# A change to a kernel

A Trainium2 kernel in raw Bass. Each change is traced through the code before it is run; then its result is given, and at the end why.

## The inputs

From the reference program:

~~~python
D_MODEL = 1024
BATCH = 1
SEQ = 256
DEPTH = 1
CHUNK = 64
EPS = 1e-6
GLA_HEADS = 4
GLA_DK = 64
GLA_DV = 128
GLA_GATE_RANK = 16
GLA_GATE_TAU = 16.0
GLA_GATE_BIAS_INIT = 2.0
ATT_HEADS = 8
ATT_DH = 64
N_BACK_CHUNKS = 8
BAND_CHUNKS = N_BACK_CHUNKS + 1
REL_CLIP = 256
MASK_VALUE = -1e30
N_EXPERTS = 32
TOP_K = 4
D_FF = D_MODEL
SWIGLU_ALPHA = 1.702
SWIGLU_LIMIT = 7.0
MOE_BLOCK = 256
GLA_QK_W = GLA_HEADS * GLA_DK
GLA_V_W = GLA_HEADS * GLA_DV
ATT_W = ATT_HEADS * ATT_DH
MIX_W = GLA_V_W + ATT_W
IN_SIZES = (GLA_QK_W, GLA_QK_W, GLA_V_W, GLA_GATE_RANK, GLA_V_W, ATT_W, ATT_W, ATT_W)
IN_W = sum(IN_SIZES)
IN_SPLITS = [int(s) for s in np.cumsum(IN_SIZES)[:-1]]
kernel_name = "hybrid_gla_bandattn_moe_block"
_drawn_inputs = setup_inputs
def setup_inputs(seed: int = 0) -> dict:
    key = jax.random.key(seed)
    ks = jax.random.split(key, 17)
    f32 = jnp.float32
    L, D = DEPTH, D_MODEL
    nrm = lambda k, shape, s: jax.random.normal(k, shape, f32) * s
    return {
        "x": nrm(ks[0], (BATCH, SEQ, D), 1.0),
        "norm1_g": 1.0 + nrm(ks[1], (L, D), 0.02),
        "w_in": nrm(ks[2], (L, D, IN_W), D ** -0.5),
        "gla_gate_up": nrm(ks[3], (L, GLA_GATE_RANK, GLA_QK_W), GLA_GATE_RANK ** -0.5),
        "gla_gate_bias": GLA_GATE_BIAS_INIT + nrm(ks[4], (L, GLA_QK_W), 0.1),
        "gla_norm_g": 1.0 + nrm(ks[5], (L, GLA_DV), 0.02),
        "q_norm_g": 1.0 + nrm(ks[6], (L, ATT_DH), 0.02),
        "k_norm_g": 1.0 + nrm(ks[7], (L, ATT_DH), 0.02),
        "rel_bias": nrm(ks[8], (L, ATT_HEADS, 2 * REL_CLIP + 1), 0.3),
        "w_out": nrm(ks[9], (L, MIX_W, D), MIX_W ** -0.5),
        "norm2_g": 1.0 + nrm(ks[10], (L, D), 0.02),
        "router_w": nrm(ks[11], (L, D, N_EXPERTS), D ** -0.5),
        "router_b": nrm(ks[12], (L, N_EXPERTS), 0.01),
        "moe_w_in": nrm(ks[13], (L, N_EXPERTS, D, 2 * D_FF), D ** -0.5),
        "moe_b_in": nrm(ks[14], (L, N_EXPERTS, 2 * D_FF), 0.01),
        "moe_w_out": nrm(ks[15], (L, N_EXPERTS, D_FF, D), D_FF ** -0.5),
        "moe_b_out": nrm(ks[16], (L, N_EXPERTS, D), 0.01),
    }
def setup_inputs(seed=0):
    import zlib
    import numpy as np
    out = dict(_drawn_inputs(seed))
    spreads = {}
    factors = {'q_norm_g': 3.012,
     'k_norm_g': 8.0,
     'moe_b_in': 8.0,
     'moe_b_out': 8.0,
     'gla_norm_g': 2.912,
     'router_b': 2.815}
    for name, (base, spread) in spreads.items():
        noise = np.random.default_rng([zlib.crc32(name.encode()), seed]).standard_normal(out[name].shape)
        drawn = base * np.exp(spread * noise) if base else spread * noise
        out[name] = __import__('jax').numpy.asarray(drawn.astype(out[name].dtype))
    for name, factor in factors.items():
        out[name] = (out[name] * factor).astype(out[name].dtype)
    return out
~~~

## The kernel

This version passes the check below. Parts that the changes do not touch are left out, as marked.

~~~python
from contextlib import ExitStack
import concourse.bass as bass
from concourse import mybir
P = 128
D = 1024
S = 256
T = S // P
CHUNK = 64
NCH = S // CHUNK
KD = D // P
EPS = 1e-6
GH, GDK, GDV, GRANK, GTAU = 4, 64, 128, 16, 16.0
AH, ADH = 8, 64
REL_CLIP = 256
MASK_VALUE = -1e30
NE, TOPK, F = 32, 4, 1024
ALPHA, LIMIT = 1.702, 7.0
GROUP = 512
UNITS = 4
SPLITS = 3
AQ, AK, AV, GQK, GV, OG = range(6)
GROUP_COL = (1552, 2064, 2576, 0, 512, 1040)
LR_COL = 1024
SLOTS = 64
ROUNDS = S // SLOTS
PAIRS = 2
EPI = 2 * PAIRS
ITERS = NE // EPI
CHUNK_F = 2048
RING = 16
JOB_CHUNKS = 2 * KD + KD
ITER_CHUNKS = PAIRS * JOB_CHUNKS
EXTRA = 4
FIRST_EXTRA = RING - EXTRA
F32 = mybir.dt.float32
F32R = mybir.dt.float32r
# ... lines 37 to 39 left out
ALU = mybir.AluOpType
ACT = mybir.ActivationFunctionType
AX = mybir.AxisListType.X
def build(nc, x, norm1_g, w_in, gla_gate_up, gla_gate_bias, gla_norm_g, q_norm_g, k_norm_g,
          rel_bias, w_out, norm2_g, router_w, router_b, moe_w_in, moe_b_in, moe_w_out,
          moe_b_out, out):
    with ExitStack() as ctx:
        def sb(name, shape, dt=F32):
            return ctx.enter_context(nc.sbuf_tensor(name, shape, dt))
        def sem(name):
            return ctx.enter_context(nc.semaphore(name))
        with nc.sbuf_tensor("split_parts", [P, 5 * CHUNK_F], F32R) as split_parts:
            parts = split_parts[:, :]
        ring = sb("ring", [P, RING, CHUNK_F])
        acc = sb("acc", [P, T, D])
        area = sb("area", [P, 15104])
        bias_parts = sb("bias_parts", [P, 3 * D], BF16)
        ident = sb("ident", [P, P])
        later = sb("later", [P, P])
        before = sb("before", [P, P])
# ... lines 60 to 63 left out
        expert_iota = sb("expert_iota", [P, NE])
        expert_diff = sb("expert_diff", [P, P])
        pair_first = sb("pair_first", [P, NE // 2])
        gains = sb("gains", [P, 19])
        w_router = sb("w_router", [P, KD, NE])
        b_router = sb("b_router", [P, NE])
        stat = sb("stat", [P, 128])
        gates = sb("gates", [P, T, NE])
# ... lines 72 to 79 left out
        def part(base, off, *dims):
            n = 1
            for d in dims:
                n *= d
            v = base[:, off:off + n]
            if len(dims) == 1:
                return v
            names = "abc"[:len(dims)]
            return v.rearrange("p (%s) -> p %s" % (" ".join(names), " ".join(names)),
                               **{c: d for c, d in zip(names, dims)})
        def split_part(off, *dims):
            return part(parts, off, *dims)
# ... lines 92 to 108 left out
        w_lr = part(area, o + 6400, KD, GRANK)
        gate_up = area[0:GRANK + 1, o + 6528:o + 6784]
        params = part(area, o + 6784, P)
        spare = ring[:, :, :].rearrange("p s f -> p (s f)")
        A0 = 6 * CHUNK_F
        scores = [part(spare, A0, AH, P), part(spare, A0 + 1024, AH, S)]
        probT = [part(spare, A0 + 3072, AH, S), part(spare, A0 + 5120, AH, P)]
        rel = [part(spare, A0 + 6144, AH, P), part(spare, A0 + 7168, AH, S)]
        att_qT = part(spare, A0 + 9216, AH // 2, S)
        att_kT = part(spare, A0 + 10240, AH // 2, S)
        square = part(spare, A0 + 11264, 2 * GROUP)
        b_in_raw = part(spare, 5 * CHUNK_F, 2 * D)
        b_out_raw = part(area, o + 4096, D)
        bias_rest = part(area, o + 5120, D)
        w_buf = [part(spare, (12 + 2 * (g % 2)) * CHUNK_F, KD, GROUP) for g in range(6)]
        w_out_sb = part(spare, 12 * CHUNK_F, KD, D)
        extra = [part(area, at, CHUNK_F) for at in (2048, 0, 11264, 9216)]
        glu_c = part(area, 0, 2, GROUP)
        sig = part(area, 1024, 2, GROUP)
        lin_c = part(area, 2048, 2, GROUP)
        act_t = part(area, 3072, 2, GROUP)
        h2_parts = [part(area, 4096 + 1024 * i, 1024).bitcast(BF16).rearrange("p (t d) -> p t d", t=T)
                    for i in range(3)]
# ... lines 132 to 138 left out
        pick = [part(area, 13632 + 128 * i, 128).bitcast(BF16).rearrange("p (t s) -> p t s", t=T)
                for i in range(PAIRS)]
# ... lines 141 to 145 left out
        bank = [ctx.enter_context(nc.psum_tensor(f"bank{i}", [P, 512], F32)) for i in range(8)]
        g1_in, g1_turned, g1_ready = map(sem, ("g1_in", "g1_turned", "g1_ready"))
        x_in0, params_in, small_in, rel_in, bias_in = map(sem, ("x_in0", "params_in", "small_in", "rel_in", "bias_in"))
# ... lines 149 to 156 left out
        pool_step, ident_ready, consts_ready, bias_split = map(sem, ("pool_step", "ident_ready", "consts_ready", "bias_split"))
# ... lines 158 to 160 left out
        params_turned, gains_ready = map(sem, ("params_turned", "gains_ready"))
# ... lines 162 to 178 left out
        att_mixed, mix_psum, x1_ready = map(sem, ("att_mixed", "mix_psum", "x1_ready"))
        sq2, root2, rstd2 = map(sem, ("sq2", "root2", "rstd2"))
        part0_ready, rest_ready, part1_ready, h2_ready = map(
            sem, ("part0_ready", "rest_ready", "part1_ready", "h2_ready"))
# ... lines 183 to 191 left out
        hiddenT_psum, hiddenT_ready, gatherT_psum, gatherT_ready = map(
            sem, ("hiddenT_psum", "hiddenT_ready", "gatherT_psum", "gatherT_ready"))
        y_psum, y_ready, comb_psum, comb_added = map(sem, ("y_psum", "y_ready", "comb_psum", "comb_added"))
        G1, G2, GN, GQ, GK = 0, KD, 2 * KD, 2 * KD + 1, 2 * KD + 2
        block = ctx.enter_context(nc.Block())
        def flag_column(quad, rnd):
            return (rnd - 1) * ITERS + quad
        def all_rounds(eng, run, no_more=None):
# ... lines 200 to 223 left out
        def _(sp):
            for t in range(T):
                sp.dma_start(acc[:, t, :], x[0, t * P:(t + 1) * P, :]).then_inc(x_in[t], 16)
            def load_group(g):
                c = GROUP_COL[g]
                sp.dma_start(w_buf[g], w_in[0, :, c:c + GROUP].rearrange("(k p) n -> p k n", p=P))\
                    .then_inc(w_in_full[g], 16)
            def fill(buf, full, quad, c):
                job, r = divmod(c, JOB_CHUNKS)
                if r < 2 * KD:
                    k, e = divmod(r, 2)
                    src = moe_w_in[0, bass.ds(quad * EPI + 2 * job + e, 1), k * P:(k + 1) * P, :]
                    dst = buf.rearrange("p (a f) -> p a f", a=1)
                    src = src.rearrange("a p f -> p a f")
                else:
                    rows, e = divmod(r - 2 * KD, 2)
                    src = moe_w_out[0, bass.ds(quad * EPI + 2 * job + e, 1), 2 * P * rows:2 * P * (rows + 1), :]
                    src = src.rearrange("a (p b) d -> p a (b d)", b=2)
                    dst = buf.rearrange("p (a f) -> p a f", a=1)
                sp.dma_start(dst, src).then_inc(full, 16)
            def fill_ring(slot, quad, c):
                fill(ring[:, slot, :], ring_full[slot], quad, c)
            def fill_extra(i):
                fill(extra[i], extra_full[i], 0, FIRST_EXTRA + i)
            for i in range(4):
# ... lines 249 to 251 left out
                    .then_inc(w_first_full[i], 16)
            load_group(AK)
            sp.dma_start(params[8:16, :], norm2_g[0].rearrange("(k p) -> k p", p=P)).then_inc(params_in, 16)
            sp.dma_start(params[16:17, :], gla_norm_g).then_inc(params_in, 16)
            for row, g in ((17, q_norm_g), (18, k_norm_g)):
                for b in range(2):
                    sp.dma_start(params[row:row + 1, b * 64:b * 64 + 64], g).then_inc(params_in, 16)
            sp.dma_start(w_lr[:, :, :], w_in[0, :, LR_COL:LR_COL + GRANK].rearrange("(k p) n -> p k n", p=P))\
                .then_inc(small_in, 16)
# ... lines 261 to 270 left out
            for i in range(3):
                rows = slice(32 * i, 32 * i + 32)
                sp.dma_start(b_in_raw[rows, :], moe_b_in[0]).then_inc(bias_in, 16)
                sp.dma_start(b_out_raw[rows, :], moe_b_out[0]).then_inc(bias_in, 16)
            def load_w_out(b):
                sp.dma_start(w_out_sb[:, 4 * b:4 * b + 4, :],
                             w_out[0, b * 512:(b + 1) * 512, :].rearrange("(k p) n -> p k n", p=P))\
                    .then_inc(w_out_full[b], 16)
            for g in (AV, GQK, GV, OG):
                sp.wait_ge(w_low_ready, UNITS * (g - 1))
                load_group(g)
            sp.wait_ge(bias_split, 1)
            fill_ring(5, 0, 5)
            for b in range(2):
                sp.wait_ge(w_low_ready, UNITS * (GV + b + 1))
                load_w_out(b)
            sp.wait_ge(units_used, UNITS * 6)
            for slot in range(5):
                fill_ring(slot, 0, slot)
            sp.wait_ge(gla_summed, 2)
            sp.wait_ge(att_psum, 2)
            for slot in range(6, 12):
                fill_ring(slot, 0, slot)
            fill_extra(0)
            sp.wait_ge(glaT_psum, 2)
            fill_extra(2)
            sp.wait_ge(att_mixed, 1)
            for slot in range(14, RING):
                fill_ring(slot, 0, slot + RING)
            sp.wait_ge(mix_psum, 4)
            fill_extra(1)
            for slot in range(12, 14):
                fill_ring(slot, 0, slot + RING)
            sp.wait_ge(h2_ready, 2)
            fill_extra(3)
            def run(it, quad, rnd):
                first = isinstance(it, int)
                for c in range(RING if first else 0, ITER_CHUNKS):
                    if first and FIRST_EXTRA + RING <= c < 2 * RING:
                        continue
                    sp.wait_ge(chunks_used, it * ITER_CHUNKS + c - RING + 1)
                    fill_ring(c % RING, quad, c)
            def store(n):
                dh, t = divmod(n, 2)
                cols = slice(dh * GROUP, (dh + 1) * GROUP)
                sp.dma_start(out[0, t * P:(t + 1) * P, cols], acc[:, t, cols]).then_inc(out_stored, 16)
            def store_after_round_0():
                for n in range(4):
                    sp.wait_ge(comb_added, 4 * PAIRS * ITERS - 3 + n)
                    store(n)
# ... lines 321 to 329 left out
        def _(pool):
            steps = [0]
            def step(ins):
                steps[0] += 1
                ins.then_inc(pool_step, 1)
                pool.wait_ge(pool_step, steps[0])
# ... lines 336 to 363 left out
            for n in range(3):
# ... lines 365 to 370 left out
                if n < 2:
                    step(ins)
            ins.then_inc(bias_split, 1)
        @block.scalar
        def _(act):
            act.dma_start(params[0:8, :], norm1_g[0].rearrange("(k p) -> k p", p=P)).then_inc(g1_in, 16)
            units = [0]
            def high_parts(count):
                for n in range(units[0], units[0] + count):
                    g, i = divmod(n, UNITS)
                    act.wait_ge(w_in_full[g] if g else w_first_full[i], 16)
                    if n >= SPLITS:
                        act.wait_ge(units_used, n - SPLITS + 1)
                    act.activation(w_high[n % SPLITS], w_buf[g][:, 2 * i:2 * i + 2, :], ACT.Copy)\
                        .then_inc(w_high_ready, 1)
                units[0] += count
            def hT_high_part(n):
                half, t = divmod(n, 2)
                act.wait_ge(hT_written, n + 1)
                act.activation(hT_high[:, 4 * half:4 * half + 4, t * P:(t + 1) * P],
                               hT[:, 4 * half:4 * half + 4, t * P:(t + 1) * P], ACT.Copy)\
                    .then_inc(hT_high_ready, 1)
# ... lines 393 to 409 left out
            def project_out(g):
                act.wait_ge(units_used, UNITS * (g + 1))
                for t in range(T):
                    act.activation(proj[:, t, g * GROUP:(g + 1) * GROUP], bank[4 + 2 * (g % 2) + t][:, :],
                                   ACT.Copy, scale=stat[:, t:t + 1]).then_inc(proj_ready, 1)
            def squares(g):
                act.wait_ge(proj_ready, 2 * g + 2)
                if g:
                    act.wait_ge(qk_summed, 2 * g)
                for t in range(T):
                    act.activation(square[:, t * GROUP:(t + 1) * GROUP], proj[:, t, g * GROUP:(g + 1) * GROUP],
                                   ACT.Square).then_inc(qk_squared, 1)
                act.wait_ge(qk_summed, 2 * g + 2)
                act.activation(stat[:, 32 + 16 * g:48 + 16 * g], stat[:, 64 + 16 * g:80 + 16 * g], ACT.Sqrt,
                               bias=eps[:, 0:1], scale=1.0 / ADH).then_inc(qk_root, 1)
# ... lines 425 to 439 left out
            for n in range(4):
# ... lines 441 to 443 left out
                act.activation(dst[:, 2 * (n % 2):2 * (n % 2) + 2, :],
                               bank[n][:, :].rearrange("p (a b) -> p a b", a=2), ACT.Copy,
                               scale=gains[:, gain:gain + 1]).then_inc(qkT_ready, 1)
            high_parts(4)
            project_out(GQK)
# ... lines 449 to 451 left out
            def exps(t):
                act.wait_ge(max_ready, t + 1)
                for h in range(AH):
                    ins = act.activation(scores[t][:, h, :], scores[t][:, h, :], ACT.Exp,
                                         bias=stat[:, 8 + 8 * t + h:9 + 8 * t + h],
                                         accum_out=stat[:, 96 + 8 * t + h:97 + 8 * t + h])
                ins.then_inc(exp_ready, 1)
# ... lines 459 to 481 left out
            act.wait_ge(proj_ready, 12)
            act.wait_ge(bias_split, 1)
            act.activation(out_gate, proj[:, :, 5 * GROUP:6 * GROUP], ACT.Sigmoid).then_inc(gate_sig, 1)
            for n in range(4):
# ... lines 486 to 500 left out
            for n in range(2):
                act.wait_ge(glaT_psum, n + 1)
                act.activation(mixT[:, 2 * n:2 * n + 2, :], bank[4 + n][:, :].rearrange("p (a b) -> p a b", a=2),
                               ACT.Copy, scale=gains[:, GN:GN + 1]).then_inc(glaT_ready, 1)
            for t in range(T):
                act.wait_ge(x1_ready, (2, 4)[t])
# ... lines 507 to 516 left out
                act.wait_ge(rest_ready, t + 1)
                act.activation(h2_parts[1][:, t, :], h2_rest, ACT.Copy).then_inc(part1_ready, 1)
            for t in range(T):
                act.wait_ge(top_ready, t + 1)
                act.activation(top_exp[:, t, :], top_val[:, t, 0:TOPK], ACT.Exp, bias=stat[:, 4 + t:5 + t])\
                    .then_inc(top_expd, 1)
            def run(it, quad, rnd):
                for a in range(PAIRS):
                    j = it * PAIRS + a
                    for hf in range(2):
                        act.wait_ge(glu_clipped, 2 * j + hf + 1)
                        act.activation(sig[:, hf, :], glu_c[:, hf, :], ACT.Sigmoid, scale=ALPHA)\
                            .then_inc(sig_ready, 1)
                    for hf in range(2):
                        act.wait_ge(hiddenT_psum, 2 * j + hf + 1)
                        act.activation(actT[:, 4 * hf:4 * hf + 4, :],
                                       bank[4 + hf][:, :].rearrange("p (a b) -> p a b", a=4), ACT.Copy)\
                            .then_inc(hiddenT_ready, 1)
                    act.wait_ge(gatherT_psum, j + 1)
                    act.activation(gatherT, bank[0][:, 0:S], ACT.Copy).then_inc(gatherT_ready, 1)
                    for dh in range(2):
                        act.wait_ge(y_psum, 2 * j + dh + 1)
                        act.activation(y_sb[:, dh, :], bank[6 + dh][:, :], ACT.Copy).then_inc(y_ready, 1)
            all_rounds(act, run)
        @block.vector
        def _(dve):
            steps = [0]
            def step(ins):
                steps[0] += 1
                ins.then_inc(vec_step, 1)
                dve.wait_ge(vec_step, steps[0])
            dve.wait_ge(g1_turned, 1)
            dve.tensor_copy(gains[:, 0:KD], bank[6][:, 0:KD]).then_inc(g1_ready, 1)
            dve.wait_ge(g1_ready, 1)
            units = [0]
            def low_parts(count):
                for n in range(units[0], units[0] + count):
                    g, i = divmod(n, UNITS)
                    dve.wait_ge(w_high_ready, n + 1)
                    dve.tensor_tensor(w_low[n % SPLITS], w_buf[g][:, 2 * i:2 * i + 2, :], w_high[n % SPLITS],
                                      ALU.subtract)\
                        .then_inc(w_low_ready, 1)
                units[0] += count
            def hT_quarter(n):
                half, t = divmod(n, 2)
                dve.wait_ge(hT_psum, n + 1)
                g = gains[:, G1 + 4 * half:G1 + 4 * half + 4].unsqueeze(2)
                dve.tensor_tensor(hT[:, 4 * half:4 * half + 4, t * P:(t + 1) * P],
                                  bank[2 * t + half][:, :].rearrange("p (c s) -> p c s", c=4),
                                  g.to_broadcast([P, 4, P]), ALU.mult).then_inc(hT_written, 1)
            def hT_low_part(n):
                half, t = divmod(n, 2)
                dve.wait_ge(hT_high_ready, n + 1)
                at = slice(4 * half, 4 * half + 4), slice(t * P, (t + 1) * P)
                dve.tensor_tensor(hT_low[:, at[0], at[1]], hT[:, at[0], at[1]], hT_high[:, at[0], at[1]],
                                  ALU.subtract).then_inc(hT_low_ready, 1)
# ... lines 573 to 583 left out
            dve.reciprocal(stat[:, 0:2], stat[:, 2:4]).then_inc(rstd1, 1)
            low_parts(2)
            dve.wait_ge(params_turned, 1)
            dve.tensor_copy(gains[:, KD:], bank[7][:, KD:19]).then_inc(gains_ready, 1)
            low_parts(2)
            def normalise(g):
                for t in range(T):
                    dve.wait_ge(qk_squared, 2 * g + t + 1)
                    dve.tensor_reduce(stat[:, 64 + 16 * g + 8 * t:72 + 16 * g + 8 * t],
                                      square[:, t * GROUP:(t + 1) * GROUP].rearrange("p (h d) -> p h d", h=AH),
                                      AX, ALU.add).then_inc(qk_summed, 1)
                dve.wait_ge(qk_root, g + 1)
                r = stat[:, 32 + 16 * g:48 + 16 * g]
                step(dve.reciprocal(r, r))
                for t in range(T):
                    v = proj[:, t, g * GROUP:(g + 1) * GROUP].rearrange("p (h d) -> p h d", h=AH)
                    rs = stat[:, 32 + 16 * g + 8 * t:40 + 16 * g + 8 * t].unsqueeze(2)
                    dve.tensor_tensor(v, v, rs.to_broadcast([P, AH, ADH]), ALU.mult).then_inc(qk_normed, 1)
# ... lines 602 to 605 left out
            dve.wait_ge(small_in, 80)
            dve.wait_ge(gains_ready, 1)
            dve.tensor_tensor(w_router[:, :, :], w_router[:, :, :],
                              gains[:, G2:G2 + KD].unsqueeze(2).to_broadcast([P, KD, NE]), ALU.mult)\
# ... lines 610 to 633 left out
            def scale_probs(t):
                dve.wait_ge(exp_ready, t + 1)
                r = stat[:, 96 + 8 * t:104 + 8 * t]
                step(dve.reciprocal(r, r))
                dve.tensor_tensor(scores[t], scores[t], r.unsqueeze(2).to_broadcast([P, AH, P * (t + 1)]), ALU.mult)\
                    .then_inc(prob_ready, 1)
# ... lines 640 to 679 left out
            for t in range(T):
# ... lines 681 to 685 left out
                ins.then_inc(gla_normed, 1)
            def residual(t, dh):
                dve.wait_ge(mix_psum, 2 * t + dh + 1)
                v = acc[:, t, dh * GROUP:(dh + 1) * GROUP]
                dve.tensor_tensor(v, bank[(6, 7, 0, 1)[2 * t + dh]][:, :], v, ALU.add).then_inc(x1_ready, 1)
            def x1_turned(t):
                dve.wait_ge(x1T_psum, 2 * t + 2)
                dve.tensor_copy(x1T[:, 4:8, t * P:(t + 1) * P], bank[3 + 2 * t][:, :].rearrange("p (a b) -> p a b", a=4))\
                    .then_inc(x1T_dve, 1)
            def rms(t):
                dve.wait_ge(root2, t + 1)
                dve.reciprocal(stat[:, t:t + 1], stat[:, 2 + t:3 + t]).then_inc(rstd2, 1)
            def split_rest(t):
                dve.wait_ge(part0_ready, t + 1)
                dve.scalar_tensor_tensor(h2_rest, acc[:, t, :], stat[:, t:t + 1], h2_parts[0][:, t, :],
                                         ALU.mult, ALU.subtract).then_inc(rest_ready, 1)
            def split_last(t):
                dve.wait_ge(part1_ready, t + 1)
                dve.tensor_tensor(h2_parts[2][:, t, :], h2_rest, h2_parts[1][:, t, :], ALU.subtract)\
                    .then_inc(h2_ready, 1)
            def choose(t):
                dve.wait_ge(logit_psum, t + 1)
# ... lines 708 to 718 left out
                dve.tensor_reduce(mask[:, t, :], onehot[:, TOPK * t:TOPK * (t + 1), :].rearrange("p k e -> p e k"),
                                  AX, ALU.add).then_inc(mask_ready, 1)
            def pick_biases(a, quad):
                dve.tensor_scalar(bias_pick[a], expert_diff[:, :], pair_first[:, bass.ds(quad * PAIRS + a, 1)], None,
                                  ALU.is_equal).then_inc(bias_pick_ready, 1)
# ... lines 724 to 746 left out
            def find_rounds():
                step(dve.tensor_reduce(counts[0:1, 32:40], bank[5][0:1, 0:NE].rearrange("p (q e) -> p q e", e=EPI),
                                       AX, ALU.max))
                for r in range(1, ROUNDS):
                    dve.tensor_scalar(flags[0:1, flag_column(0, r):flag_column(0, r) + ITERS], counts[0:1, 32:40],
                                      float(SLOTS * r), None, ALU.is_gt)
                step(dve.tensor_reduce(counts[0:1, 40:41], counts[0:1, 32:40], AX, ALU.max))
                dve.tensor_scalar(flags[0:1, 24:25], counts[0:1, 40:41], float(SLOTS), None, ALU.is_gt)\
                    .then_inc(flags_ready, 1)
            def spread_gates():
# ... lines 757 to 768 left out
                step(ins)
            def route(j, a, quad, rnd, gated):
                for e in range(2):
                    for t in range(T):
                        n = quad * EPI + 2 * a + e
                        at = slot_of[:, t, rnd, bass.ds(n, 1)]
                        if gated:
                            ins = dve.tensor_scalar(pick_gated[a][:, t, e * SLOTS:(e + 1) * SLOTS], slot_iota[:, :],
                                                    at, gates[:, t, bass.ds(n, 1)], ALU.is_equal, ALU.mult)
                        else:
                            ins = dve.tensor_scalar(pick[a][:, t, e * SLOTS:(e + 1) * SLOTS], slot_iota[:, :],
                                                    at, None, ALU.is_equal)
                ins.then_inc(gated_ready if gated else route_ready, 1)
            def packed(j, a, halves=(0, 1)):
                for n in halves:
                    dve.wait_ge(pack_psum, 2 * j + n + 1)
                    g = gains[:, G2 + 4 * n:G2 + 4 * n + 4].unsqueeze(2)
                    dve.tensor_tensor(xeT[a][:, 4 * n:4 * n + 4, :], bank[6 + n][:, :].rearrange("p (c s) -> p c s", c=4),
                                      g.to_broadcast([P, 4, P]), ALU.mult).then_inc(pack_ready, 1)
            def hidden(j):
                for hf in range(2):
                    dve.wait_ge(hidden_psum, 4 * j + 2 * hf + 1)
                    dve.tensor_scalar(glu_c[:, hf, :], bank[hf][:, :], LIMIT, None, ALU.min).then_inc(glu_clipped, 1)
                    dve.wait_ge(hidden_psum, 4 * j + 2 * hf + 2)
                    dve.tensor_scalar(lin_c[:, hf, :], bank[2 + hf][:, :], LIMIT, -LIMIT, ALU.min, ALU.max)\
                        .then_inc(lin_clipped, 1)
                for hf in range(2):
                    dve.wait_ge(sig_ready, 2 * j + hf + 1)
                    dve.tensor_tensor(sig[:, hf, :], glu_c[:, hf, :], sig[:, hf, :], ALU.mult).then_inc(glu_ready, 1)
                    dve.wait_ge(glu_ready, 2 * j + hf + 1)
                    dve.scalar_tensor_tensor(act_t[:, hf, :], lin_c[:, hf, :], 1.0, sig[:, hf, :], ALU.add, ALU.mult)\
                        .then_inc(hidden_ready, 1)
            def combine(j):
                for n in range(4):
                    dh, t = divmod(n, 2)
                    dve.wait_ge(comb_psum, 3 * j + max(n, 1))
                    v = acc[:, t, dh * GROUP:(dh + 1) * GROUP]
                    dve.tensor_tensor(v, bank[4 + n][:, :], v, ALU.add).then_inc(comb_added, 1)
            def run(it, quad, rnd):
                j = it * PAIRS
                first = isinstance(it, int)
                if not first:
                    dve.wait_ge(comb_psum, 3 * j)
                    pick_biases(0, quad)
                route(j, 0, quad, rnd, False)
                if first:
                    packed(0, 0, (0,))
                    spread_gates()
                    find_rounds()
                pick_biases(1, quad)
                route(j + 1, 1, quad, rnd, False)
                route(j, 0, quad, rnd, True)
                route(j + 1, 1, quad, rnd, True)
                packed(j, 0, (1,) if first else (0, 1))
                hidden(j)
                packed(j + 1, 1)
                combine(j)
                hidden(j + 1)
                combine(j + 1)
# ... lines 828 to 830 left out
        def _(pe):
            pe.wait_ge(ident_ready, 1)
            pe.wait_ge(g1_in, 16)
            pe.transpose(bank[6][:, 0:KD], params[0:KD, :], ident[0:KD, 0:KD]).then_inc(g1_turned, 1)
            for half in range(2):
                for t in range(T):
# ... lines 837 to 841 left out
            def project(g, middle=None):
                if g >= 2:
                    pe.wait_ge(proj_ready, 2 * (g - 1))
                if g == 1:
                    pe.wait_ge(gains_ready, 1)
                for i in range(UNITS):
                    if i == 2 and middle:
                        middle()
                    n = g * UNITS + i
                    pe.wait_ge(w_low_ready, n + 1)
                    high, low = w_high[n % SPLITS], w_low[n % SPLITS]
                    for t in range(T):
                        if g == 0:
                            pe.wait_ge(hT_low_ready, 2 * (i // 2) + t + 1)
                        for kk in range(2):
                            k = 2 * i + kk
                            for h, w in ((hT_high, high), (hT_high, low), (hT_low, high)):
                                ins = pe.matmul(bank[4 + 2 * (g % 2) + t][:, :], h[:, k, t * P:(t + 1) * P], w[:, kk, :],
                                                start=(k == 0 and w is high and h is hT_high),
                                                stop=(k == KD - 1 and h is hT_low))
                    ins.then_inc(units_used, 1)
            project(AQ)
            pe.wait_ge(params_in, 16 * 6)
            pe.transpose(bank[7][:, 0:19], params[0:19, :], ident[0:19, 0:19]).then_inc(params_turned, 1)
            project(AK)
            pe.wait_ge(small_in, 80)
            for t in range(T):
# ... lines 869 to 872 left out
            def turn_low_rank():
                pe.wait_ge(low_rank_ready, 2)
                for t in range(T):
                    ins = pe.transpose(bank[1][0:GRANK, t * P:(t + 1) * P], low_rank[:, t, :], ident[:, :])
                ins.then_inc(lrT_psum, 1)
# ... lines 878 to 966 left out
            for n in range(NCH):
# ... lines 968 to 972 left out
                if c:
                    ins.then_inc(gla_psum, 1)
            def mix(t, first_k, cols=(0, 1)):
                for dh in cols:
                    for k in range(first_k, first_k + 4):
                        ins = pe.matmul(bank[(6, 7, 0, 1)[2 * t + dh]][:, :], mixT[:, k, t * P:(t + 1) * P],
                                        w_out_sb[:, k, dh * GROUP:(dh + 1) * GROUP], start=(k == 4), stop=(k == 3))
                    if first_k == 0:
                        ins.then_inc(mix_psum, 1)
                    elif t == 1 and dh == 1:
                        ins.then_inc(att_mixed, 1)
            def turn_x1(t, half):
                pe.wait_ge(x1_ready, 2 * t + half + 1)
                for k in range(4 * half, 4 * half + 4):
                    ins = pe.transpose(bank[2 + 2 * t + half][:, (k % 4) * P:(k % 4 + 1) * P],
                                       acc[:, t, k * P:(k + 1) * P], ident[:, :])
                ins.then_inc(x1T_psum, 1)
            def logits(t):
                pe.wait_ge(x1T_act, t + 1)
                for k in range(KD):
                    if k == 4:
                        pe.wait_ge(x1T_dve, t + 1)
                    ins = pe.matmul(bank[6 + t][:, 0:NE], x1T[:, k, t * P:(t + 1) * P], w_router[:, k, :],
                                    start=(k == 0), stop=(k == KD - 1))
                ins.then_inc(logit_psum, 1)
# ... lines 998 to 1027 left out
            def pack(j, a, first, halves=(0, 1)):
                pe.wait_ge(route_ready, j + 1)
                if first:
                    pe.wait_ge(h2_ready, 2)
                elif a == 0:
                    pe.wait_ge(comb_added, 4 * j)
                for c in range(4 * halves[0], 4 * halves[-1] + 4):
                    for t in range(T):
                        for i in range(3):
                            ins = pe.matmul(bank[6 + c // 4][:, (c % 4) * P:(c % 4 + 1) * P],
                                            h2_parts[i][:, t, c * P:(c + 1) * P], pick[a][:, t, :],
                                            start=(t == 0 and i == 0), stop=(t == T - 1 and i == 2))
                            if a == 1 and c == 0 and t == 0 and i == 0:
                                ins.then_inc(chunks_used, 1)
                    if c % 4 == 3:
                        ins.then_inc(pack_psum, 1)
            def chunk(c, first):
                return extra[c - FIRST_EXTRA] if first and FIRST_EXTRA <= c < RING else ring[:, c % RING, :]
            def arrived(it, c, first):
                if first and FIRST_EXTRA <= c < RING:
                    pe.wait_ge(extra_full[c - FIRST_EXTRA], 16)
                    return
                fills = c // RING + (1 if c % RING < FIRST_EXTRA else 0)
                pe.wait_ge(ring_full[c % RING], it * (16 * (ITER_CHUNKS // RING)) + 16 * fills)
            def hidden_bias(j, a, first):
                pe.wait_ge(bias_pick_ready, j + 1)
                if first:
                    pe.wait_ge(bias_split, 1)
                    pe.wait_ge(x1_ready, 4)
                    pe.wait_ge(x1T_act, 1)
# ... lines 1058 to 1064 left out
            def up(it, j, a, first):
# ... lines 1066 to 1068 left out
                for k in range(KD):
                    if first and k == KD // 2:
                        pack(j, 0, True, (1,))
                    if k % (KD // 2) == 0:
                        pe.wait_ge(pack_ready, 2 * j + 1 + 2 * k // KD)
                    c = a * JOB_CHUNKS + 2 * k
                    arrived(it, c, first)
                    arrived(it, c + 1, first)
                    for n in (0, 2, 1, 3):
                        for e in range(2):
                            ins = pe.matmul(bank[n][64 * e:64 * e + 64, :], xeT[a][:, k, 64 * e:64 * e + 64],
                                            chunk(c + e, first)[:, n * GROUP:(n + 1) * GROUP],
                                            start=False, stop=(k == KD - 1), skip_group_check=True)
                            if n == 3 and (e == 0 or k < KD - 1):
                                ins.then_inc(chunks_used, 1)
                        if k == KD - 1:
                            ins.then_inc(hidden_psum, 1)
            def turn(j, a, first):
                if not first:
                    pe.wait_ge(comb_added, 4 * j)
                for hf in range(2):
                    pe.wait_ge(hidden_ready, 2 * j + hf + 1)
                    for i in range(4):
                        pair, b = divmod(i, 2)
                        ins = pe.transpose(bank[4 + hf][:, i * P:(i + 1) * P],
                                           act_t[:, hf, 2 * P * pair + b:2 * P * (pair + 1):2], ident[:, :])
                        if a == 1 and hf == 0 and i == 0:
                            ins.then_inc(chunks_used, 1)
                    ins.then_inc(hiddenT_psum, 1)
# ... lines 1098 to 1101 left out
            def down(it, j, a, first):
# ... lines 1103 to 1106 left out
                    pe.matmul(bank[6 + dh][:, :], bias_pick[a], bias_parts[:, c0:c0 + GROUP],
                              start=True, stop=False, skip_group_check=True)
                for k in range(KD):
                    rows, b = divmod(k, 2)
                    c = a * JOB_CHUNKS + 2 * KD + 2 * rows
                    if b == 0:
                        arrived(it, c, False)
                        arrived(it, c + 1, False)
                    for dh in range(2):
                        for e in range(2):
                            f = b * D + dh * GROUP
                            ins = pe.matmul(bank[6 + dh][64 * e:64 * e + 64, :], actT[:, k, 64 * e:64 * e + 64],
                                            ring[:, (c + e) % RING, f:f + GROUP], start=False, stop=(k == KD - 1),
                                            skip_group_check=True)
                            if b == 1 and dh == 1 and (e == 0 or k < KD - 1):
                                ins.then_inc(chunks_used, 1)
                        if k == KD - 1:
                            ins.then_inc(y_psum, 1)
            def spread(j):
                pe.wait_ge(gatherT_ready, j + 1)
                for n in range(4):
                    dh, t = divmod(n, 2)
                    pe.wait_ge(y_ready, 2 * j + 1 + dh)
                    ins = pe.matmul(bank[4 + n][:, :], gatherT[:, t * P:(t + 1) * P], y_sb[:, dh, :],
                                    start=True, stop=True)
                    ins.then_inc(comb_psum if n else chunks_used, 1)
            def run(it, quad, rnd):
                first = isinstance(it, int)
                j = it * PAIRS
                if not first:
                    pack(j, 0, False)
                up(it, j, 0, first)
                pack(j + 1, 1, False)
                turn(j, 0, first)
                down(it, j, 0, first)
                spread(j)
                up(it, j + 1, 1, False)
                turn(j + 1, 1, False)
                down(it, j + 1, 1, False)
                spread(j + 1)
            all_rounds(pe, run)
_INS = ['x', 'norm1_g', 'w_in', 'gla_gate_up', 'gla_gate_bias', 'gla_norm_g', 'q_norm_g', 'k_norm_g',
        'rel_bias', 'w_out', 'norm2_g', 'router_w', 'router_b', 'moe_w_in', 'moe_b_in', 'moe_w_out', 'moe_b_out']
_OUTS = [((1, S, D), 'float32')]
def kernel(**inputs):
# ... lines 1152 to 1157 left out
    for name in _INS:
        a = _np.ascontiguousarray(inputs[name])
        arrays[f"in_{name}_dram"] = a
        args.append(nc.dram_tensor(f"in_{name}_dram", a.shape, _mybir.dt.from_np(a.dtype), kind="ExternalInput").ap())
    for i, (shape, dtype) in enumerate(_OUTS):
        dt = _mybir.dt.from_np(_np.dtype(dtype))
        args.append(nc.dram_tensor(f"out_{i}_dram", shape, dt, kind="ExternalOutput").ap())
# ... lines 1165 to 1168 left out
~~~

## The check

Each version is built for the chip and then run in the instruction-level simulator with its race detector on. The run must end, and the outputs must be finite and agree with the reference within bounds. A version can fail by a data race, a semaphore race, a deadlock, NaN or inf, wrong values, a read of memory that it has not written, or a refusal by the build. The simulator fills memory that was never written with NaN and refuses most reads of bytes that still belong to an earlier tile.

## Change 1, to the kernel above

~~~diff
--- before.py
+++ after.py
@@ -26,11 +26,14 @@
 PAIRS = 2
 EPI = 2 * PAIRS
 ITERS = NE // EPI
-CHUNK_F = 2048
-RING = 16
-JOB_CHUNKS = 2 * KD + KD
+SPARE_F = 2048
+ROWS_IN, ROWS_OUT = 2, 4
+CHUNK_F = ROWS_IN * 2 * F
+RING = 8
+IN_CHUNKS = 2 * KD // ROWS_IN
+JOB_CHUNKS = IN_CHUNKS + 2 * KD // ROWS_OUT
 ITER_CHUNKS = PAIRS * JOB_CHUNKS
-EXTRA = 4
+EXTRA = 2
 FIRST_EXTRA = RING - EXTRA
 F32 = mybir.dt.float32
 F32R = mybir.dt.float32r
@@ -48,7 +51,7 @@
             return ctx.enter_context(nc.sbuf_tensor(name, shape, dt))
         def sem(name):
             return ctx.enter_context(nc.semaphore(name))
-        with nc.sbuf_tensor("split_parts", [P, 5 * CHUNK_F], F32R) as split_parts:
+        with nc.sbuf_tensor("split_parts", [P, 5 * SPARE_F], F32R) as split_parts:
             parts = split_parts[:, :]
         ring = sb("ring", [P, RING, CHUNK_F])
         acc = sb("acc", [P, T, D])
@@ -64,7 +67,7 @@
         expert_iota = sb("expert_iota", [P, NE])
         expert_diff = sb("expert_diff", [P, P])
         pair_first = sb("pair_first", [P, NE // 2])
-        gains = sb("gains", [P, 19])
+        gains = sb("gains", [P, 19 + KD])
         w_router = sb("w_router", [P, KD, NE])
         b_router = sb("b_router", [P, NE])
         stat = sb("stat", [P, 128])
@@ -109,20 +112,21 @@
         w_lr = part(area, o + 6400, KD, GRANK)
         gate_up = area[0:GRANK + 1, o + 6528:o + 6784]
         params = part(area, o + 6784, P)
+        row_gains = area[32:36, o + 6528:o + 6784]
         spare = ring[:, :, :].rearrange("p s f -> p (s f)")
-        A0 = 6 * CHUNK_F
+        A0 = 6 * SPARE_F
         scores = [part(spare, A0, AH, P), part(spare, A0 + 1024, AH, S)]
         probT = [part(spare, A0 + 3072, AH, S), part(spare, A0 + 5120, AH, P)]
         rel = [part(spare, A0 + 6144, AH, P), part(spare, A0 + 7168, AH, S)]
         att_qT = part(spare, A0 + 9216, AH // 2, S)
         att_kT = part(spare, A0 + 10240, AH // 2, S)
         square = part(spare, A0 + 11264, 2 * GROUP)
-        b_in_raw = part(spare, 5 * CHUNK_F, 2 * D)
+        b_in_raw = part(spare, 5 * SPARE_F, 2 * D)
         b_out_raw = part(area, o + 4096, D)
         bias_rest = part(area, o + 5120, D)
-        w_buf = [part(spare, (12 + 2 * (g % 2)) * CHUNK_F, KD, GROUP) for g in range(6)]
-        w_out_sb = part(spare, 12 * CHUNK_F, KD, D)
-        extra = [part(area, at, CHUNK_F) for at in (2048, 0, 11264, 9216)]
+        w_buf = [part(spare, (12 + 2 * (g % 2)) * SPARE_F, KD, GROUP) for g in range(6)]
+        w_out_sb = part(spare, 12 * SPARE_F, KD, D)
+        extra = [part(area, at, CHUNK_F) for at in (0, 9216)]
         glu_c = part(area, 0, 2, GROUP)
         sig = part(area, 1024, 2, GROUP)
         lin_c = part(area, 2048, 2, GROUP)
@@ -192,7 +196,7 @@
         hiddenT_psum, hiddenT_ready, gatherT_psum, gatherT_ready = map(
             sem, ("hiddenT_psum", "hiddenT_ready", "gatherT_psum", "gatherT_ready"))
         y_psum, y_ready, comb_psum, comb_added = map(sem, ("y_psum", "y_ready", "comb_psum", "comb_added"))
-        G1, G2, GN, GQ, GK = 0, KD, 2 * KD, 2 * KD + 1, 2 * KD + 2
+        G1, G2, GN, GQ, GK, G2ROW = 0, KD, 2 * KD, 2 * KD + 1, 2 * KD + 2, 2 * KD + 3
         block = ctx.enter_context(nc.Block())
         def flag_column(quad, rnd):
             return (rnd - 1) * ITERS + quad
@@ -230,17 +234,17 @@
                     .then_inc(w_in_full[g], 16)
             def fill(buf, full, quad, c):
                 job, r = divmod(c, JOB_CHUNKS)
-                if r < 2 * KD:
+                if r < IN_CHUNKS:
                     k, e = divmod(r, 2)
-                    src = moe_w_in[0, bass.ds(quad * EPI + 2 * job + e, 1), k * P:(k + 1) * P, :]
-                    dst = buf.rearrange("p (a f) -> p a f", a=1)
-                    src = src.rearrange("a p f -> p a f")
+                    rows = slice(k * ROWS_IN * P, (k + 1) * ROWS_IN * P)
+                    src = moe_w_in[0, bass.ds(quad * EPI + 2 * job + e, 1), rows, :]
+                    src = src.rearrange("a (p b) f -> p a (b f)", b=ROWS_IN)
                 else:
-                    rows, e = divmod(r - 2 * KD, 2)
-                    src = moe_w_out[0, bass.ds(quad * EPI + 2 * job + e, 1), 2 * P * rows:2 * P * (rows + 1), :]
-                    src = src.rearrange("a (p b) d -> p a (b d)", b=2)
-                    dst = buf.rearrange("p (a f) -> p a f", a=1)
-                sp.dma_start(dst, src).then_inc(full, 16)
+                    k, e = divmod(r - IN_CHUNKS, 2)
+                    rows = slice(k * ROWS_OUT * P, (k + 1) * ROWS_OUT * P)
+                    src = moe_w_out[0, bass.ds(quad * EPI + 2 * job + e, 1), rows, :]
+                    src = src.rearrange("a (p b) d -> p a (b d)", b=ROWS_OUT)
+                sp.dma_start(buf.rearrange("p (a f) -> p a f", a=1), src).then_inc(full, 16)
             def fill_ring(slot, quad, c):
                 fill(ring[:, slot, :], ring_full[slot], quad, c)
             def fill_extra(i):
@@ -252,6 +256,7 @@
                     .then_inc(w_first_full[i], 16)
             load_group(AK)
             sp.dma_start(params[8:16, :], norm2_g[0].rearrange("(k p) -> k p", p=P)).then_inc(params_in, 16)
+            sp.dma_start(row_gains, norm2_g[0].rearrange("(k n) -> k n", k=4)).then_inc(params_in, 16)
             sp.dma_start(params[16:17, :], gla_norm_g).then_inc(params_in, 16)
             for row, g in ((17, q_norm_g), (18, k_norm_g)):
                 for b in range(2):
@@ -279,30 +284,25 @@
             for g in (AV, GQK, GV, OG):
                 sp.wait_ge(w_low_ready, UNITS * (g - 1))
                 load_group(g)
-            sp.wait_ge(bias_split, 1)
-            fill_ring(5, 0, 5)
             for b in range(2):
                 sp.wait_ge(w_low_ready, UNITS * (GV + b + 1))
                 load_w_out(b)
             sp.wait_ge(units_used, UNITS * 6)
-            for slot in range(5):
+            sp.wait_ge(bias_split, 1)
+            for slot in range(3):
                 fill_ring(slot, 0, slot)
             sp.wait_ge(gla_summed, 2)
             sp.wait_ge(att_psum, 2)
-            for slot in range(6, 12):
+            for slot in range(3, 6):
                 fill_ring(slot, 0, slot)
+            sp.wait_ge(att_mixed, 1)
+            fill_ring(7, 0, 7 + RING)
+            sp.wait_ge(mix_psum, 4)
             fill_extra(0)
+            fill_ring(6, 0, 6 + RING)
             sp.wait_ge(glaT_psum, 2)
-            fill_extra(2)
-            sp.wait_ge(att_mixed, 1)
-            for slot in range(14, RING):
-                fill_ring(slot, 0, slot + RING)
-            sp.wait_ge(mix_psum, 4)
+            sp.wait_ge(h2_ready, 2)
             fill_extra(1)
-            for slot in range(12, 14):
-                fill_ring(slot, 0, slot + RING)
-            sp.wait_ge(h2_ready, 2)
-            fill_extra(3)
             def run(it, quad, rnd):
                 first = isinstance(it, int)
                 for c in range(RING if first else 0, ITER_CHUNKS):
@@ -584,7 +584,8 @@
             dve.reciprocal(stat[:, 0:2], stat[:, 2:4]).then_inc(rstd1, 1)
             low_parts(2)
             dve.wait_ge(params_turned, 1)
-            dve.tensor_copy(gains[:, KD:], bank[7][:, KD:19]).then_inc(gains_ready, 1)
+            dve.tensor_copy(gains[:, KD:G2ROW], bank[7][:, KD:G2ROW])
+            dve.tensor_copy(gains[:, G2ROW:], bank[6][:, 0:KD]).then_inc(gains_ready, 1)
             low_parts(2)
             def normalise(g):
                 for t in range(T):
@@ -782,7 +783,7 @@
             def packed(j, a, halves=(0, 1)):
                 for n in halves:
                     dve.wait_ge(pack_psum, 2 * j + n + 1)
-                    g = gains[:, G2 + 4 * n:G2 + 4 * n + 4].unsqueeze(2)
+                    g = gains[:, G2ROW + 4 * n:G2ROW + 4 * n + 4].unsqueeze(2)
                     dve.tensor_tensor(xeT[a][:, 4 * n:4 * n + 4, :], bank[6 + n][:, :].rearrange("p (c s) -> p c s", c=4),
                                       g.to_broadcast([P, 4, P]), ALU.mult).then_inc(pack_ready, 1)
             def hidden(j):
@@ -861,8 +862,11 @@
                                                 stop=(k == KD - 1 and h is hT_low))
                     ins.then_inc(units_used, 1)
             project(AQ)
-            pe.wait_ge(params_in, 16 * 6)
-            pe.transpose(bank[7][:, 0:19], params[0:19, :], ident[0:19, 0:19]).then_inc(params_turned, 1)
+            pe.wait_ge(params_in, 16 * 7)
+            pe.transpose(bank[7][:, 0:19], params[0:19, :], ident[0:19, 0:19])
+            for b in range(ROWS_IN):
+                ins = pe.transpose(bank[6][:, b:KD:ROWS_IN], row_gains[:, b::ROWS_IN], ident[32:36, 32:36])
+            ins.then_inc(params_turned, 1)
             project(AK)
             pe.wait_ge(small_in, 80)
             for t in range(T):
@@ -1032,10 +1036,12 @@
                 elif a == 0:
                     pe.wait_ge(comb_added, 4 * j)
                 for c in range(4 * halves[0], 4 * halves[-1] + 4):
+                    rows, b = divmod(c, ROWS_IN)
+                    cols = slice(rows * ROWS_IN * P + b, (rows + 1) * ROWS_IN * P, ROWS_IN)
                     for t in range(T):
                         for i in range(3):
                             ins = pe.matmul(bank[6 + c // 4][:, (c % 4) * P:(c % 4 + 1) * P],
-                                            h2_parts[i][:, t, c * P:(c + 1) * P], pick[a][:, t, :],
+                                            h2_parts[i][:, t, cols], pick[a][:, t, :],
                                             start=(t == 0 and i == 0), stop=(t == T - 1 and i == 2))
                             if a == 1 and c == 0 and t == 0 and i == 0:
                                 ins.then_inc(chunks_used, 1)
@@ -1071,15 +1077,18 @@
                         pack(j, 0, True, (1,))
                     if k % (KD // 2) == 0:
                         pe.wait_ge(pack_ready, 2 * j + 1 + 2 * k // KD)
-                    c = a * JOB_CHUNKS + 2 * k
-                    arrived(it, c, first)
-                    arrived(it, c + 1, first)
+                    rows, b = divmod(k, ROWS_IN)
+                    c = a * JOB_CHUNKS + 2 * rows
+                    if b == 0:
+                        arrived(it, c, first)
+                        arrived(it, c + 1, first)
                     for n in (0, 2, 1, 3):
                         for e in range(2):
+                            f = b * 2 * F + n * GROUP
                             ins = pe.matmul(bank[n][64 * e:64 * e + 64, :], xeT[a][:, k, 64 * e:64 * e + 64],
-                                            chunk(c + e, first)[:, n * GROUP:(n + 1) * GROUP],
+                                            chunk(c + e, first)[:, f:f + GROUP],
                                             start=False, stop=(k == KD - 1), skip_group_check=True)
-                            if n == 3 and (e == 0 or k < KD - 1):
+                            if b == ROWS_IN - 1 and n == 3 and (e == 0 or k < KD - 1):
                                 ins.then_inc(chunks_used, 1)
                         if k == KD - 1:
                             ins.then_inc(hidden_psum, 1)
@@ -1089,9 +1098,7 @@
                 for hf in range(2):
                     pe.wait_ge(hidden_ready, 2 * j + hf + 1)
                     for i in range(4):
-                        pair, b = divmod(i, 2)
-                        ins = pe.transpose(bank[4 + hf][:, i * P:(i + 1) * P],
-                                           act_t[:, hf, 2 * P * pair + b:2 * P * (pair + 1):2], ident[:, :])
+                        ins = pe.transpose(bank[4 + hf][:, i * P:(i + 1) * P], act_t[:, hf, i::ROWS_OUT], ident[:, :])
                         if a == 1 and hf == 0 and i == 0:
                             ins.then_inc(chunks_used, 1)
                     ins.then_inc(hiddenT_psum, 1)
@@ -1107,8 +1114,8 @@
                     pe.matmul(bank[6 + dh][:, :], bias_pick[a], bias_parts[:, c0:c0 + GROUP],
                               start=True, stop=False, skip_group_check=True)
                 for k in range(KD):
-                    rows, b = divmod(k, 2)
-                    c = a * JOB_CHUNKS + 2 * KD + 2 * rows
+                    rows, b = divmod(k, ROWS_OUT)
+                    c = a * JOB_CHUNKS + IN_CHUNKS + 2 * rows
                     if b == 0:
                         arrived(it, c, False)
                         arrived(it, c + 1, False)
@@ -1118,7 +1125,7 @@
                             ins = pe.matmul(bank[6 + dh][64 * e:64 * e + 64, :], actT[:, k, 64 * e:64 * e + 64],
                                             ring[:, (c + e) % RING, f:f + GROUP], start=False, stop=(k == KD - 1),
                                             skip_group_check=True)
-                            if b == 1 and dh == 1 and (e == 0 or k < KD - 1):
+                            if b == ROWS_OUT - 1 and dh == 1 and (e == 0 or k < KD - 1):
                                 ins.then_inc(chunks_used, 1)
                         if k == KD - 1:
                             ins.then_inc(y_psum, 1)
~~~

### Trace

1. Hunks in order.
- Constants: `CHUNK_F` 4096, `RING` 8, `IN_CHUNKS` 8, `JOB_CHUNKS` 12, `ITER_CHUNKS` 24, `EXTRA` 2, `FIRST_EXTRA` 6.
- `split_parts`, `A0`, `b_in_raw`, `w_buf`, `w_out_sb` use `SPARE_F` 2048: same bytes as before.
- `gains` grows to 27 columns, `G2ROW` = 19; new view `row_gains`; `extra` at area 0 and 9216, 4096 wide each.
- `fill`: two or four weight rows per partition.
- New DMA into `row_gains` on `params_in`.
- Prologue fills reordered, with their waits.
- VectorE: second copy, from `bank[6]`; `packed` reads `G2ROW`.
- TensorE: `params_in` 112, two new transposes into `bank[6]`.
- `pack`, `up`, `turn`, `down`: strided columns, chunk indices, `chunks_used` conditions.

2. `params_in`: DMAs are norm2 rows, `row_gains`, `gla_norm_g`, four q/k halves: 7 × 16 = 112, the full count. `row_gains` is partitions 32..35 of columns o+6528..o+6784; `gate_up` holds partitions 0..16 of them. Disjoint.

3. New transposes. Input `row_gains[:, b::2]` is [4,128], with `ident[32:36, 32:36]` a 4×4 identity starting at the same partition 32. The Trainium skill, "TensorE: Matmul & The Clock Gate", has the row tile follow the operands' start partition, at 0/32/64/96; 32 is legal. Output `bank[6][:, b:8:2]` is [128,4], fp32, step 2. The Trainium skill, "PSUM — Partial Sum Buffer", gives misplaced stepped outputs for transposes of 1- or 2-byte elements; these are 4-byte. The neighbouring transpose on row tile 0 writes `bank[7]`, a different bank. Values: column 2r+b, partition p = `norm2_g[256r + 2p + b]`.

4. Is `bank[6]` free when TensorE overwrites columns 0..7? Its earlier reader is `dve.tensor_copy(gains[:, 0:KD], bank[6][:, 0:KD])`, followed by `dve.wait_ge(g1_ready, 1)`. All later VectorE work follows that wait, and `project(AQ)` waits on `w_low_ready`, raised by later VectorE instructions. AQ (g=0) uses banks 4, 5. Next writer: `project(AK)`, banks 6, 7, behind `pe.wait_ge(gains_ready, 1)`.

5. `gains_ready` now sits on the second copy only; the first copy (bank 7, columns 8..18) carries no increment. Likewise `params_turned` sits on the last transpose. For TensorE, matmuls complete in program order per the page of step 3. For VectorE the queue is strict FIFO per the PSUM page, the two copies write disjoint columns and neither reads the other. The printed `residual`-style pattern aside, the increment on the later instruction of the in-order queue covers both.

6. Layouts. `fill`, in: chunk r=2k+e holds rows 256k+2p+b at offset b·2048. `pack` c=2·rows+b picks columns 256·rows+b+2p; c=7: 769..1023 step 2, 128 values. `up` k=7: rows 3, b 1, chunks 6, 7, f = 2048+n·512. Gain column c matches step 3. Out: chunk 8+2k'+e holds rows 512k'+4p+b. `turn` puts hidden index 512·hf+4p+i at `actT[:, 4hf+i]`; `down` k=4hf+i gives rows=hf, b=i, f = 1024b+512dh ≤ 3584. The contractions agree.

7. `chunks_used` per job. `up`: b==1 at k=1,3,5,7, two each less the last: 7. `down`: k=3 (2), k=7 (e=0): 3. The two deferred: job 0's chunk 7 in `pack(j+1,1)`, chunk 11 in `spread(j)` n=0; job 1's chunk 19 in `turn` a=1, chunk 23 in `spread(j+1)`. 24 per iteration, in chunk order.

8. `ring_full`. First iteration: c 0..5 by prologue, 6, 7 in extras, 8..13 by `run`, 14, 15 by prologue (skipped: 14 ≤ c < 16), 16..23 by `run`. `arrived`: c=8 slot 0 fills 2; c=14 slot 6 fills 1; c=22 fills 2; it=1, c=6: 48+0... slot 6 has 2 fills (32) after iteration 0, and c=6 of it=1 is the third: 48. Agrees. Slot 0, it=1, c=0: 48+16, fourth fill. Agrees. Refill c=8 waits `chunks_used` ≥ 1; c=22 waits 15, chunk 14 used. No cycle: SP stays eight chunks ahead.

9. Ring aliasing. Slots 0..2 are old slots 0..5: `split_parts` (freed, `units_used` ≥ 24) and `b_in_raw` (`bias_split`); both waits precede. Slots 3..5 are old 6..11 with the same two waits. Slot 7 is old 14, 15 after `att_mixed`; slot 6 old 12, 13 after `mix_psum` ≥ 4. Same guards.

10. Extras. New `extra[0]` is area 0..4096: old 2048..4096 (filled after `att_psum`, `gla_summed`) and old 0..2048 (after `mix_psum` ≥ 4). It is now filled after `mix_psum` ≥ 4, the later of the two. New `extra[1]` is 9216..13312: old 11264..13312 (after `glaT_psum` ≥ 2) and 9216..11264 (after `h2_ready` ≥ 2); both waits kept. Earlier tenants are covered.

11. Later tenants of the extras. `extra[0]` overlaps `glu_c`, `sig`, `lin_c`, `act_t`. Before: area 0..2048 held chunk 13, 2048..4096 chunk 12, both read at k=6. Now area 0..4096 holds chunk 6, expert e=0, read at k=6 and k=7. In `up` at k=7 the order is n=0 (e 0, 1), `hidden_psum` +1, n=2, +1, n=1, n=3. VectorE `hidden(0)` passes `hidden_psum` ≥ 1 after n=0 and writes `glu_c[:, 0, :]`, area 0..512. Do remaining matmuls read those bytes? At k=7, b=1, they read 2048+n·512: n=2 3072..3584, n=1 2560..3072, n=3 3584..4096. Area 0..512 was read at k=6, complete in order. Clear.

12. After `hidden_psum` ≥ 2 (n=0, n=2 done) VectorE writes `lin_c[:, 0, :]`, area 2048..2560, which is the n=0 slice, already consumed. ScalarE writes `sig[:, 0]`, 1024..1536, a k=6 slice, behind `glu_clipped`. After ≥ 3 (n=1 done): `glu_c[:, 1]` 512..1024, and `sig[:, 1]` 1536..2048, both k=6 slices. After ≥ 4: `lin_c[:, 1]` 2560..3072. `act_t` 3072..4096 is written after the wait for 4 in VectorE's order. Every overwrite follows its reader.

13. `extra[1]`, chunk 7, is read until the last matmul of `up` (b=1 part: 11264..13312). The views laid over 9216..13312 are in left-out lines. Formerly 9216..11264 was read through k=7 and 11264..13312 at k=7 (chunk 14, all four n); now 9216..11264 finishes at k=6 and 11264..13312 at the e=1 matmul, one instruction later per n, still under the same `hidden_psum` increments, and the deferred `chunks_used` in `pack`.

14. A bank check in `pack`: flags and destinations unchanged; only the bf16 stationary operand gains step 2, within the column-step range of the page in step 3. `semaphore` lists for `ring_full` and `extra_full` are left out. SBUF grows by 32 bytes per partition.

15. No fault follows from the printed lines. The riskiest new accesses are the stepped transposes into `bank[6]`, closed by `dve.wait_ge(g1_ready, 1)` before and `pe.wait_ge(gains_ready, 1)` after, and the `lin_c[:, 0, :]` write over chunk 6, closed by `dve.wait_ge(hidden_psum, 4 * j + 2 * hf + 2)`. The version is forecast to pass.

Verdict before the run: it passes the check (chance of passing: 66 in 100).

### Result

The version passed the check. It also gave the right result on a Trainium2 chip.

## Why change 1 passed

A near version failed with a data race:

~~~text
PsumBankConflict: PSUM bank conflict (core 0): PE WRITE(bank7) and the earlier PE WRITE(bank7) both use PSUM bank 7, partitions 0-31, and nothing orders them: the earlier instruction is PE instruction #66 and engine PE is only synchronized with PE instructions through #29. PSUM collision: two Tensor Engine matmuls from different row tiles (stationary operands at SBUF partitions 0 and 32, tiling mode 32x128) write the same PSUM bank quadrant (partitions 0-127 and 0-127) without ordering. The PE array runs different row tiles of one tiling mode concurrently; on trn2 this is NRT error 1004 (PSUM_COLLISION) at 4 or more fp32 columns per matmul and silently wrong sums at 1-2 columns.
[cut]
~~~

From that version to this one:

~~~diff
--- before.py
+++ after.py
@@ -585,5 +585,6 @@
             low_parts(2)
             dve.wait_ge(params_turned, 1)
-            dve.tensor_copy(gains[:, KD:], bank[7][:, KD:19 + KD]).then_inc(gains_ready, 1)
+            dve.tensor_copy(gains[:, KD:G2ROW], bank[7][:, KD:G2ROW])
+            dve.tensor_copy(gains[:, G2ROW:], bank[6][:, 0:KD]).then_inc(gains_ready, 1)
             low_parts(2)
             def normalise(g):
@@ -865,5 +866,5 @@
             pe.transpose(bank[7][:, 0:19], params[0:19, :], ident[0:19, 0:19])
             for b in range(ROWS_IN):
-                ins = pe.transpose(bank[7][:, G2ROW + b:G2ROW + KD:ROWS_IN], row_gains[:, b::ROWS_IN], ident[32:36, 32:36])
+                ins = pe.transpose(bank[6][:, b:KD:ROWS_IN], row_gains[:, b::ROWS_IN], ident[32:36, 32:36])
             ins.then_inc(params_turned, 1)
             project(AK)
~~~

The riskiest addition is the pair of transposes of `row_gains`. Their operands start at partition 32 (`row_gains = area[32:36, ...]`, `ident[32:36, 32:36]`), while the transpose just before them, `pe.transpose(bank[7][:, 0:19], params[0:19, :], ident[0:19, 0:19])`, starts at partition 0. These are two row tiles, and no wait stands between them.

The rule comes from the Trainium skill, "PSUM — Partial Sum Buffer": different row tiles must not write one bank at the same time, and software has to keep them apart. The near version wrote `bank[7][:, G2ROW + b:G2ROW + KD:ROWS_IN]`. Its columns 19..26 are disjoint from 0..18, but the bank is the same. Its message reports two unordered PE writes to bank 7 from stationary operands at partitions 0 and 32. These are the printed transposes: the lines that differ move only the `row_gains` pair and its copy to `bank[6]`, and the version then passes. Message and page agree.

The passing line is `bank[6][:, b:KD:ROWS_IN]`, a different bank, read by the added copy from `bank[6][:, 0:KD]`. Bank 6 is free at that point. The earlier row-tile-0 transpose into it is ordered through `g1_turned`, `g1_ready` and `w_low_ready`, which `project(AQ)` waits on. The next writer, `project(AK)`, stands behind `pe.wait_ge(gains_ready, 1)`, now raised by the bank 6 copy. In the kernel before the change, the bank 7 transpose had no such neighbour from partition 32.

The trace in hindsight. Step 3 decided it: it noted row tile 32 and that the row-tile-0 neighbour writes `bank[7]`, a different bank. Step 4 closed both sides of `bank[6]`.

Step 8's "48+0" holds: at it=1, c=6, `arrived` gives fills 0, so the wait is for 48, the third fill of slot 6. Step 13's comparison of old chunk 14 with new chunk 7 holds too.

Steps 9, 10, 13 and 14 rested on left-out lines: the tenants of the ring and `area`, and the semaphore lists. The pass, in the simulator and on the chip, leaves no fault showing there or in the stepped fp32 output.

To carry over. When a change adds a matmul or transpose whose operands start at partition 32, 64 or 96 beside one of the same tiling mode that starts at 0, check that the two write different PSUM banks or quadrants or have a semaphore wait or an explicit drain between them; disjoint columns of one bank quadrant are not enough.
